# A change to a kernel

A Trainium2 kernel in raw Bass. Each change is traced through the code before it is run; then its result is given, and at the end why.

## The inputs

From the reference program:

~~~python
D_MODEL = 1024
BATCH = 1
SEQ = 256
DEPTH = 1
DEC_BATCH = 8
DEC_SEQ = 4
PAST_LEN = 2048
PAGE_SIZE = 128
LRU_WIDTH = D_MODEL
LRU_HEADS = 16
LRU_HEAD_DIM = LRU_WIDTH // LRU_HEADS
CONV_WIDTH = 4
LRU_C = 8.0
POOL_WIDTH = D_MODEL
POOL_WINDOWS = (2, 4, 8, 16)
POOL_GROUPS = len(POOL_WINDOWS)
POOL_GROUP_DIM = POOL_WIDTH // POOL_GROUPS
POOL_BUF = max(POOL_WINDOWS) - 1
N_EXPERTS = 32
TOP_K = 4
D_EXPERT = D_MODEL
SWIGLU_LIMIT = 7.0
SWIGLU_ALPHA = 1.702
PLE_DIM = 256
EPS = 1e-6
IN_COLS = LRU_WIDTH + POOL_WIDTH + 2 * D_MODEL
kernel_name = "hybrid_rglru_pool_moe_decode_step"
~~~

The reference program's inputs, by name, type and shape:

~~~text
x_prompt: float32 [1, 256, 1024]
x_sample: float32 [8, 4, 1024]
p_prompt: float32 [1, 1, 256, 256]
p_sample: float32 [1, 8, 4, 256]
state_lru_h: float32 [1, 8, 1024]
state_conv: float32 [1, 8, 3, 1024]
state_pool: float32 [1, 8, 15, 1024]
g_mix: float32 [1, 1024]
w_in: float32 [1, 1024, 4096]
conv_w: float32 [1, 4, 1024]
conv_b: float32 [1, 1024]
w_rg_a: float32 [1, 16, 64, 64]
b_rg_a: float32 [1, 1024]
w_rg_x: float32 [1, 16, 64, 64]
b_rg_x: float32 [1, 1024]
lru_lambda: float32 [1, 1024]
pool_w: float32 [1, 4, 256, 256]
pool_scale: float32 [1, 1024]
w_proj_a: float32 [1, 1024, 1024]
w_proj_b: float32 [1, 1024, 1024]
w_out: float32 [1, 1024, 1024]
g_moe: float32 [1, 1024]
w_router: float32 [1, 1024, 32]
b_router: float32 [1, 32]
w_gate_up: float32 [1, 32, 1024, 2048]
b_gate_up: float32 [1, 32, 2048]
w_down: float32 [1, 32, 1024, 1024]
b_down: float32 [1, 32, 1024]
g_ple: float32 [1, 1024]
w_ple_gate: float32 [1, 1024, 1024]
w_ple: float32 [1, 256, 1024]
g_ple_post: float32 [1, 1024]
g_final: float32 [1024]
~~~

## The kernel

This version passes the check below. Parts that the changes do not touch are left out, as marked.

~~~python
from contextlib import ExitStack
import concourse.bass as bass
from concourse import mybir
ALU = mybir.AluOpType
ACT = mybir.ActivationFunctionType
AX = mybir.AxisListType
F32 = mybir.dt.float32
BF16 = mybir.dt.bfloat16
I32 = mybir.dt.int32
U32 = mybir.dt.uint32
P = 128
D = 1024
KC = D // P
SEQ = 256
DB, DS = 8, 4
NTOK = SEQ + DB * DS
TT = 3
# ... lines 18 to 26 left out
NE = 32
TOPK = 4
CAP = 64
PASSES = -(-NTOK // CAP)
NCH = NE * PASSES
# ... lines 32 to 40 left out
CHUNK_BANK = {"gate": 0, "hT": 0, "up": 1, "out": 2}
B_S, B_Y = 3, [4, 5, 6, 7, 3]
B_X = [6, 7]
FIRST_INPUTS = [(("xg", "ahead"), B_X[0]), (("xg", 0), B_X[1]), (("xg", 2), B_X[0]), (("xg", 4), B_X[1])]
# ... lines 45 to 50 stand in the diff
GU_PIECES, PIECES = KC // 2, KC // 2 + 2
QUAD_PIECES = 4 * PIECES
BIAS_PARTS = 3
BIAS_ROWS = BIAS_PARTS * NE
# ... lines 55 to 71 left out
def plan_psum():
    turns, uses = {}, [0] * 8
    ring, at = [0, 1, 2, 7], [0]
    def take(name, bank=None):
# ... lines 76 to 86 left out
    at[0] = 1
# ... lines 88 to 110 left out
    late = [("state", i, h) for i in (2, 0, 1) for h in range(2)] + [("pT", t) for t in range(TT)] \
        + [("ple", t, h) for t in range(TT) for h in range(2)]
    late_uses = [0] * 8
    for i, name in enumerate(late):
        bank = 4 + i % 4
        turns[name] = (bank, uses[bank] + 2 * LATE_QUAD * (2 if bank in B_X else 1) + late_uses[bank])
        late_uses[bank] += 1
    return turns, uses, late_uses
# ... lines 119 to 129 left out
def hybrid_layer(nc, x_prompt, x_sample, p_prompt, p_sample, state_lru_h, state_conv, state_pool,
# ... lines 131 to 135 left out
    turns, bank_uses, late_uses = plan_psum()
    ctx = ExitStack()
    with ctx:
        def sb(name, shape, dt=F32):
            return ctx.enter_context(nc.sbuf_tensor(name, shape, dt))
# ... lines 141 to 143 left out
        ring = sb("ring", [P, SLOTS, KC, 512])
        x_tok = sb("x_tok", [P, TT, D])
        u_tok = sb("u_tok", [P, TT, D])
        work = sb("work", [P, 5, KC * NTOK])
        uT, ya, yb, ga, gb = (work[:, i, :].rearrange("p (c t) -> p c t", c=KC) for i in range(5))
        ident = sb("ident", [P, P])
        before = sb("before", [P, P], BF16)
        ones = sb("ones", [P, P], BF16)
        iota_cap = sb("iota_cap", [P, CAP])
        iota_pass = sb("iota_pass", [P, PASSES])
# ... lines 154 to 160 left out
        wrouter = sb("wrouter", [P, KC, NE])
        brouter = sb("brouter", [P, NE])
        vec = sb("vec", [P, NVEC])
        gain_pairs = sb("gain_pairs", [P, KC])
        lam = carve(12 * KC).rearrange("p (i c) -> p i c", i=12)
        expert_col = sb("expert_col", [P, NE + 1], BF16)
# ... lines 167 to 169 left out
        tails = sb("tails", [P, 2, KC, TAIL])
# ... lines 171 to 174 left out
        stat = sb("stat", [P, 5, 4, TT])
        root_spare = sb("root_spare", [P, TT])
        sig_spare = sb("sig_spare", [P, TT])
        logits = sb("logits", [P, TT, NE])
        top = sb("top", [P, TT, 8])
        topi = sb("topi", [P, TT, 8], U32)
        topf = sb("topf", [P, TT, 8])
        wts = sb("wts", [P, TT, 8])
        chosen = sb("chosen", [P, TT, NE])
        member = sb("member", [P, TT, NE], BF16)
# ... lines 185 to 191 stand in the diff
        flat_x = x_tok[:].rearrange("p t d -> p (t d)")
        xc, r_, i_, a_ = (flat_u[:, k * 2 * XC_W:(k + 1) * 2 * XC_W].rearrange("p (c w) -> p c w", c=2)
                          for k in range(4))
        xb, s1, s2 = (flat_x[:, k * 2 * XB_W:(k + 1) * 2 * XB_W].rearrange("p (c w) -> p c w", c=2)
# ... lines 196 to 204 left out
        xg = flat_w[:, 0:2 * KC * CAP].rearrange("p (i c s) -> p c i s", i=2, c=KC)
# ... lines 206 to 208 left out
        hT = sg.rearrange("p (c s) -> p c s", s=CAP)
# ... lines 210 to 215 left out
        below = sb("below", [P, PASSES])
        iota_slot = sb("iota_slot", [P, CAP])
# ... lines 218 to 226 left out
        sel = [flat_w[:, at:at + 2 * CAP] for at in (4 * W + 2 * D, 4 * W + 2 * D + 2 * CAP, 2 * D)]
# ... lines 228 to 235 left out
        filled = [sem(f"psum_filled{b}") for b in range(8)]
        emptied = [sem(f"psum_emptied{b}") for b in range(8)]
# ... lines 238 to 268 left out
        pick_gu_ready = sem("pick_gu_ready")
        pick_d_ready = sem("pick_d_ready")
# ... lines 271 to 311 left out
        def place(Q, i, q):
            at = PIECES * i + q
            if isinstance(Q, int) and Q == 0 and at < SLOTS:
                return at, 0
            return (at - 1) % SLOTS, Q * (QUAD_PIECES // SLOTS) + (at - 1) // SLOTS
        def piece_rows(Q, i, q):
            if isinstance(Q, int) and Q == 0 and PIECES * i + q == EXTRA:
                return extra_rows
            rows = whole_piece(place(Q, i, q)[0])
# ... lines 321 to 325 left out
        def wait_filled(eng, name):
            bank, turn = turns[name]
            eng.wait_ge(filled[bank], turn + 1)
# ... lines 329 to 334 left out
        def begin_chunk(eng, kind, n):
            bank, turn = chunk_turn(kind, n)
            eng.wait_ge(emptied[bank], turn + bank_uses[bank])
            return bank
        def chunk_filled(eng, kind, n):
            bank, turn = chunk_turn(kind, n)
            eng.wait_ge(filled[bank], turn + (bank_uses[bank] + 1))
            return bank
        def chunk_read(eng, kind, n):
            bank, turn = chunk_turn(kind, n)
# ... lines 345 to 352 stand in the diff
            return m * 2 + (bank_uses[bank] - 1 + (late_uses[bank] if late else 0))
        tail_turns = plan_tail()
        def wait_tail_filled(eng, name):
            bank, turn = tail_turns[name]
# ... lines 357 to 361 left out
        class Chain:
# ... lines 363 to 370 left out
            def link(self, ins):
                self.need(self(ins))
# ... lines 373 to 383 left out
        def _(sp):
            def piece(dst_slot, src):
                return sp.dma_start(ring[:, dst_slot, :, :], src.rearrange("(k p) c -> p k c", p=P))
            def front_piece_used(w, j):
                bank, turn = turns[last_product(w, j)]
                sp.wait_ge(filled[bank], turn + 1)
            for t in range(2):
                sp.dma_start(x_tok[:, t, :], x_prompt[0, P * t:P * t + P, :]).then_inc(x_landed[t], 16)
            sp.dma_start(x_tok[0:32, 2, :], x_sample.rearrange("b t d -> (b t) d")).then_inc(x_landed[2], 16)
            def half_piece(k0):
                rows = FRONT_IN["in"][P * k0:P * k0 + 4 * P, 0:512].rearrange("(k p) c -> p k c", p=P)
                return sp.dma_start(ring[:, FRONT[0][2], k0:k0 + 4, :], rows)
# ... lines 396 to 398 left out
            for w, j, s in FRONT[1:]:
                if (w, j) == ("in", 1):
                    for kind, wg in enumerate((w_rg_a, w_rg_x)):
                        heads = wg[0].rearrange("(c q) i j -> q i c j", q=2)
                        for q in range(2):
                            at = 64 * (q ^ kind)
                            sp.dma_start(gate_a[64 * q:64 * q + 64, :, at:at + 64], heads[q]) \
                                .then_inc(gates_landed, 16)
                    sp.wait_ge(hist_landed, 16 * 3)
                    sp.dma_start(poolw[:], pool_w[0].rearrange("g (k p) c -> p g k c", p=P)).then_inc(small_landed, 16)
                    sp.dma_start(wrouter[:], w_router[0].rearrange("(k p) e -> p k e", p=P)).then_inc(small_landed, 16)
                    sp.dma_start(brouter[:], b_router[0:1, :].partition_broadcast(P)).then_inc(small_landed, 16)
# ... lines 411 to 416 left out
            def piece_used(q, n):
                if q == GU_PIECES - 1 or q == PIECES - 1:
                    chunk_filled(sp, "up" if q < GU_PIECES else "out", n)
                else:
                    sp.wait_ge(piece_used_up[q], n + 1)
            def ring_place_used(quads, at):
                i, q = divmod(at + QUAD_PIECES - SLOTS, PIECES)
                piece_used(q, quads * 4 + i)
            def expert_piece(r, q, e):
                if q < GU_PIECES:
                    src = gu_rows[bass.ds(e * D + 2 * P * q, 2 * P), :].rearrange("(p k) c -> p (k c)", k=2)
                else:
                    src = dn_rows[bass.ds(e * D + 4 * P * (q - GU_PIECES), 4 * P), :] \
                        .rearrange("(p k) c -> p (k c)", k=4)
                sp.dma_start(whole_piece(r), src).then_inc(piece_landed[r], 16)
            def quad_pieces(quads, e0):
                for at in range(QUAD_PIECES):
                    ring_place_used(quads, at)
                    expert_piece((at - 1) % SLOTS, at % PIECES, e0 + at // PIECES)
            def extra_piece():
                i, q = divmod(EXTRA, PIECES)
                sp.wait_ge(bias_cast, BIAS_PARTS)
                sp.wait_ge(merged_ready, KC)
                src = w_gate_up[0, i, 2 * P * q:2 * P * q + 2 * P, :].rearrange("(p k) c -> p k c", k=2)
                for k in range(2):
                    sp.dma_start(extra_rows[k], src[:, k, :]).then_inc(extra_landed, 16)
            wait_filled(sp, ("gate", 3, 3))
            wait_filled(sp, ("pool", PG - 1, 1))
            sp.wait_ge(h_scanned, PG)
            sp.wait_ge(mult_ready, PG)
            wait_read(sp, ("z", 15))
# ... lines 448 to 452 left out
                    front_piece_used(*holder[s])
                expert_piece(at, at % PIECES, at // PIECES)
            for at in range(EXTRA + 1, QUAD_PIECES):
# ... lines 456 to 469 stand in the diff
                             .rearrange("(k p) c -> p k c", p=P)).then_inc(t_landed, 16)
            for t in range(TT):
                sp.wait_ge(y_ready, t + 1)
                dst = y_prompt[0, P * t:P * t + P, :] if t < 2 else y_sample.rearrange("b t d -> (b t) d")
                sp.dma_start(dst, y_tok[0:ROWS[t], t, :]).then_inc(y_stored, 16)
            sp.wait_ge(y_stored, 16 * TT)
        @block.gpsimd
        def _(pool):
# ... lines 478 to 485 left out
            nc.gpsimd.iota(iota_cap[:], pattern=[[1, CAP]], base=0, channel_multiplier=0,
                           allow_small_or_imprecise_dtypes=True).then_inc(consts_set, 1)
            nc.gpsimd.iota(iota_slot[:], pattern=[[1, CAP]], base=1, channel_multiplier=0,
                           allow_small_or_imprecise_dtypes=True).then_inc(consts_set, 1)
            nc.gpsimd.iota(iota_pass[:], pattern=[[CAP, PASSES]], base=0, channel_multiplier=0,
# ... lines 491 to 493 left out
            for dst, src in ((raw_hist[0:DB * PB, :], state_pool[0].rearrange("b t d -> (b t) d")),
                             (raw_hist[DB * PB:P, :], state_lru_h[0]),
                             (raw_conv[0:DB * (CONV - 1), :], state_conv[0].rearrange("b t d -> (b t) d"))):
                pool.dma_start(dst, src).then_inc(hist_landed, 16)
# ... lines 498 to 506 left out
            for i in range(BIAS_PARTS):
                pool.dma_start(bias[NE * i:NE * i + NE, 0:2 * D], b_gate_up[0]).then_inc(bias_landed, 16)
                pool.dma_start(bias[NE * i:NE * i + NE, 2 * D:3 * D], b_down[0]).then_inc(bias_landed, 16)
# ... lines 510 to 528 left out
            for dst, src in stores:
                pool.dma_start(dst, src).then_inc(state_stored, 16)
# ... lines 531 to 543 left out
        def _(pe):
# ... lines 545 to 549 left out
            def turn_block(bank, col, src, rows, width=P):
                return pe.transpose(ps[0:width, bank, col:col + rows], src, ident[0:rows, 0:rows])
            def product(name, pairs, out):
# ... lines 553 to 555 left out
                mm.then_inc(filled[b], 1)
# ... lines 557 to 560 left out
            def channel_block(name, s, c, rhs):
                col = (c % 4) * P
                if name == ("z", z_order()[0]):
# ... lines 564 to 570 left out
                    mm.then_inc(filled[b], 1)
# ... lines 572 to 574 left out
            def column_products(kind, t, rows, weights):
# ... lines 576 to 581 left out
                for k, row in enumerate(rows):
                    if kind == "out":
                        pe.wait_ge(merged_ready, k + 1)
                    for name, w, b in zip(names, weights, banks):
                        mm = pe.matmul(ps[column_half(name), b, :], row, w[k], start=(k == 0),
                                       stop=(k == len(rows) - 1))
                        if k == len(rows) - 1:
                            mm.then_inc(filled[b], 1)
            pe.wait_ge(consts_set, 6)
            def turn_input(c, t):
                b = turns[("uT", c)][0]
                mm = turn_block(b, t * P, x_tok[0:ROWS[t], t, c * P:c * P + P], ROWS[t])
                if t == TT - 1:
                    mm.then_inc(filled[b], 1)
            for t in range(TT):
# ... lines 597 to 599 left out
                if t == 1:
                    pe.wait_ge(vec_landed[0], 16 * len(shares[0]))
                    b = begin("vec0")
                    turn_block(b, 0, raw_vec[0:V_LAM, :], V_LAM).then_inc(filled[b], 1)
# ... lines 604 to 608 left out
            mm.then_inc(filled[b], 1)
# ... lines 610 to 612 left out
            def turn_histories():
                pe.wait_ge(hist_landed, 16 * 3)
                for i in range(3):
# ... lines 616 to 619 left out
                    mm.then_inc(filled[b], 1)
            seen = {0}
            for n, c in enumerate(z_order()):
# ... lines 623 to 627 left out
                if n == 1:
                    pe.wait_ge(vec_landed[1], 16 * len(shares[1]))
                    b = begin("vec1")
                    turn_block(b, 0, raw_vec[0:NVEC, :], NVEC).then_inc(filled[b], 1)
# ... lines 632 to 662 left out
            def turn_residual(t, h):
# ... lines 664 to 667 left out
                mm.then_inc(filled[b], 1)
            logits_bank = begin("logits")
            def router_logits(t):
# ... lines 671 to 678 left out
                mm.then_inc(filled[logits_bank] if t == TILES[-1] else logits_ready, 1)
            def out_block(half, t, ks, b):
# ... lines 681 to 683 left out
                if KC - 1 in ks:
                    mm.then_inc(filled[b], 1)
# ... lines 686 to 709 left out
            tile_ranks(ranks, 0, [2]).then_inc(filled[ranks], 1)
# ... lines 711 to 726 left out
            gather_ahead(range(1, 4)).then_inc(filled[inputs_ahead], 1)
# ... lines 728 to 733 left out
            mm.then_inc(filled[b], 1)
            def turn_state(i, src):
                for h in range(2):
# ... lines 737 to 739 left out
                    mm.then_inc(filled[b], 1)
            def turn_tails():
# ... lines 742 to 745 left out
                for t in range(TT):
# ... lines 747 to 749 left out
                    mm.then_inc(filled[b], 1)
# ... lines 751 to 756 left out
            def half(g):
                return slice(g * CAP, g * CAP + CAP)
            def gather(m, late):
                pe.wait_ge(sel_ready, m + 1)
                for b in B_X:
                    pe.wait_ge(emptied[b], inputs_gathered(b, m, late) - 1)
                    for c in range(4):
                        for t in TILES:
                            mm = gather_block(b, 4 * B_X.index(b) + c, t, t == TILES[0], t == TILES[-1])
                    mm.then_inc(filled[b], 1)
            def turn_hidden(n):
# ... lines 768 to 770 left out
                mm.then_inc(filled[b], 1)
            h_fours = up.rearrange("p (c k) -> p k c", k=4)
            h_blocks = [h_fours[:, k, :] for k in range(4)]
            def begin_sums(kind, n, pick, at):
                b = begin_chunk(pe, kind, n)
                for g in range(2):
                    pe.matmul(ps[half(g), b, :], pick[0:BIAS_ROWS, :],
                              bias_parts[0:BIAS_ROWS, at + 512 * g:at + 512 * g + 512],
                              start=True, stop=False)
            def gather_last_tile(c0):
# ... lines 781 to 783 left out
                mm.then_inc(filled[b], 1)
            def gather_rest():
# ... lines 786 to 789 left out
                mm.then_inc(filled[b], 1)
            def weigh_gate_up(Q, i, m, late):
                first = isinstance(m, int) and m == 0
                for k in range(KC):
                    if first and i == 0 and k == 2:
                        gather_rest()
                    if first and i == 0 and k in (0, 2, 4):
                        wait_read(pe, ("xg", k))
                    elif i % 2 == 0 and k % 4 == 0 and not first:
                        b = B_X[k // 4]
                        pe.wait_ge(emptied[b], inputs_gathered(b, m, late))
                    q = k // 2
                    if k % 2 == 0:
                        rows = piece_rows(Q, i, q)
                        if rows is extra_rows:
                            pe.wait_ge(extra_landed, 32)
                        else:
                            s, turn = place(Q, i, q)
                            pe.wait_ge(piece_landed[s], turn * 16 + 16)
                    for kind, at in (("gate", 0), ("up", D)):
# ... lines 810 to 814 left out
                        if k == KC - 1:
                            mm.then_inc(filled[b], 1)
                    if k % 2 == 1 and k < KC - 1:
                        mm.then_inc(piece_used_up[q], 1)
            def weigh_down(Q, i):
                b = CHUNK_BANK["out"]
                for j in range(2):
                    q = GU_PIECES + j
                    s, turn = place(Q, i, q)
# ... lines 824 to 826 left out
                        for g in range(2):
                            mm = pe.matmul(ps[half(g), b, :], hT[:, 4 * j + k, :],
                                           whole_piece(s)[:, at + 512 * g:at + 512 * g + 512],
                                           start=False, stop=(4 * j + k == KC - 1))
# ... lines 831 to 847 stand in the diff
                    begin_sums("gate", n, pick_gu, 0)
                    begin_sums("up", n, pick_gu, D)
                    if isinstance(n, int) and n == 0:
                        pe.wait_ge(sel_ready, 1)
                        gather_last_tile(0)
                        gather_last_tile(2)
                    weigh_gate_up(Q, i, m, late or (embeds and i == 2))
                    if i % 2 == 0 and not (isinstance(m, int) and m == 0):
                        add_pair(m, late or (embeds and i == 2))
                    if embeds and i == 0:
# ... lines 858 to 864 stand in the diff
                    if i % 2 == 1:
                        pe.wait_ge(sel_w_ready, m + 1)
                        pe.wait_ge(emptied[B_S], m * 2 + bank_uses[B_S])
                        for t in range(TT):
                            mm = pe.transpose(ps[:, B_S, t * P:t * P + P], sel_w[:, t, :], ident[:])
                        mm.then_inc(filled[B_S], 1)
                    pe.wait_ge(pick_d_ready, n + 1)
                    begin_sums("out", n, pick_d[:], 2 * D)
                    chunk_read(pe, "hT", n)
                    weigh_down(Q, i)
# ... lines 875 to 898 stand in the diff
                    for c in range(4):
                        mm = turn_block(b, c * P, x2[0:ROWS[t], t, (4 * h + c) * P:(4 * h + c) * P + P], ROWS[t])
                    mm.then_inc(t_filled[b], 1)
            pe.wait_ge(t_landed, 16 * 4)
# ... lines 903 to 923 left out
        def _(act):
# ... lines 925 to 955 left out
            def lru_gates(p):
                if p:
                    act.wait_ge(h_scanned, p)
                for kind, dst, bias in ((0, r_, V_BRA), (1, i_, V_BRX)):
                    for i in range(2):
                        c = 2 * p + i
                        for q in range(2):
# ... lines 963 to 965 left out
                            ins = nc.scalar.activation(dst[own, i, :], ps[src, b, 0:XC_W], ACT.Sigmoid,
# ... lines 967 to 977 left out
                for i in range(2):
                    last = nc.scalar.activation(r_[:, i, :], r_[:, i, :], ACT.Tanh,
                                                scale=lam[:, 7, 2 * p + i:2 * p + i + 1])
                last.then_inc(decay_ready, 1)
# ... lines 982 to 985 left out
            def lru_out(p):
                act.wait_ge(h_scanned, p + 1)
                for i in range(2):
                    nc.scalar.copy(ya[:, 2 * p + i, 0:SEQ], xc[:, i, 0:SEQ])
                    last = nc.scalar.copy(ya[:, 2 * p + i, SEQ:NTOK].rearrange("p (b t) -> p b t", b=DB),
                                          xc[:, i, SEQ:XC_W].rearrange("p (b w) -> p b w", b=DB)[:, :, CONV - 1:])
                last.then_inc(ya_ready, 1)
# ... lines 993 to 998 left out
            def z_gate(c):
                b = wait_filled(act, ("z", c))
                dst = ga[:, c - 16, :] if c < 24 else gb[:, c - 24, :]
                nc.scalar.activation(dst, ps[:, b, 0:NTOK], ACT.Sigmoid).then_inc(emptied[b], 1)
# ... lines 1003 to 1035 left out
            def keep_channels(t, h):
                b = wait_filled(act, ("xT", t, h))
                dst = uT[:, :, tok(t)] if t != TILES[-1] else xT_last
                nc.scalar.copy(dst[:, 4 * h:4 * h + 4, :],
# ... lines 1040 to 1080 left out
            def keep_tails():
                for h in range(2):
                    wait_filled(act, ("state", 2, h))
                for i in (2, 0, 1):
                    for h in range(2):
                        b = wait_filled(act, ("state", i, h))
                        dst = state_h[:, 512 * h:512 * h + 512] if i == 2 else \
                            state_z[0:TAIL, i, 512 * h:512 * h + 512]
                        nc.scalar.copy(dst, ps[0:TAIL, b, :]).then_inc(emptied[b], 1)
# ... lines 1090 to 1112 left out
            def quad(Q, begins=False, embeds=False):
                for i in range(4):
                    n, m = Q * 4 + i, Q * 2 + i // 2
                    if embeds and i == 2:
                        embedding_squares()
                    chunk_read(act, "gate", n)
                    nc.scalar.activation(sg, gate, ACT.Sigmoid, scale=ALPHA).then_inc(sig_ready, 1)
                    if embeds and i == 0:
                        keep_tails()
                    if embeds and i == 1:
                        keep_embedding()
                    keep_hidden(n)
                    if begins and i == EXTRA // PIECES:
                        copy_residual()
                    if i % 2 == 1:
                        act.wait_ge(filled[B_S], m * 2 + (bank_uses[B_S] + 1))
                        nc.scalar.copy(sel_wT.rearrange("p t s -> p (t s)"), ps[:, B_S, 0:TT * P]) \
                            .then_inc(emptied[B_S], 1)
                    b = chunk_filled(act, "out", n)
                    rows = o_pair[CAP * (i % 2):CAP * (i % 2) + CAP, :]
                    nc.scalar.copy(rows[:, 0:512], ps[0:CAP, b, :])
# ... lines 1134 to 1153 stand in the diff
            act.wait_ge(means[3], 1)
            nc.scalar.activation(stat[:, 3, 2, :], stat[:, 3, 1, :], ACT.Sqrt).then_inc(roots[3], 1)
            act.wait_ge(x2_squared, 1)
            for t in range(TT):
# ... lines 1158 to 1173 left out
        def _(dve):
# ... lines 1175 to 1181 left out
            step.link(V.memset(xa[:].rearrange("p b (c w) -> p (b c) w", c=2)[:, :, 0:CONV - 1], 0.0))
            def mean(g, rows, cols):
                V.tensor_scalar(stat[0:rows, g, 1, cols], stat[0:rows, g, 0, cols], 1.0 / D, EPS,
                                ALU.mult, ALU.add).then_inc(means[g], 1)
            dve.wait_ge(x_landed[1], 16)
            step.link(V.tensor_tensor(u_tok[:, 1, :], x_tok[:, 1, :], x_tok[:, 1, :], ALU.mult))
            step.link(V.tensor_reduce(stat[:, 0, 0, 1:2], u_tok[:, 1, :], AX.X, ALU.add))
# ... lines 1189 to 1205 left out
            for i in range(BIAS_PARTS):
                rows = slice(NE * i, NE * i + NE)
                V.tensor_copy(expert_col[rows, 0:NE], ident[rows, rows])
                V.tensor_copy(expert_col[rows, NE:NE + 1], ident[rows, NE * i:NE * i + 1])
# ... lines 1210 to 1216 left out
            step.link(V.tensor_scalar(L[0], lm, -1.0, None, ALU.mult))
            V.tensor_tensor(L[1], lm, L[0], ALU.max).then_inc(lam_abs, 1)
            step.link(V.tensor_scalar(L[3], L[0], 0.0, None, ALU.max))
            dve.wait_ge(lam_exp, 1)
            step.link(V.tensor_scalar(L[4], L[2], 2.0, None, ALU.add))
            step.link(V.reciprocal(L[5], L[4]))
            step.link(V.tensor_tensor(L[8], L[2], L[5], ALU.mult))
            step.link(V.tensor_tensor(L[9], L[8], L[8], ALU.mult))
            step.link(V.tensor_scalar(L[10], L[9], 1.0 / 17, None, ALU.mult))
            for m in range(15, 1, -2):
                step.link(V.scalar_tensor_tensor(out=L[10], in0=L[10], scalar=1.0 / m, in1=L[9], op0=ALU.add,
                                                 op1=ALU.mult))
            step.link(V.scalar_tensor_tensor(out=L[11], in0=L[10], scalar=1.0, in1=L[8], op0=ALU.add, op1=ALU.mult))
            step.link(V.scalar_tensor_tensor(out=L[11], in0=L[11], scalar=2.0, in1=L[3], op0=ALU.mult, op1=ALU.add))
            V.tensor_scalar(L[6], L[11], -8.0, None, ALU.mult)
            V.tensor_scalar(L[7], L[11], 8.0, None, ALU.mult).then_inc(lam_set, 1)
            def conv(p):
# ... lines 1234 to 1238 left out
                for k in range(CONV):
                    for i in range(2):
# ... lines 1241 to 1243 left out
                        if k == 0:
                            ins = V.tensor_scalar(xc[:, i, :], src, w, vec[:, V_CB + c:V_CB + c + 1],
                                                  ALU.mult, ALU.add)
                        else:
                            step.need(before_[i])
                            ins = V.scalar_tensor_tensor(out=xc[:, i, :], in0=src, scalar=w, in1=xc[:, i, :],
# ... lines 1250 to 1254 left out
            def pooling(g):
                for i in range(2):
                    wait_read(dve, ("z", 8 + 2 * g + i))
                src, dst, spare = xb, s1, s2
                for lev in range(g + 1):
# ... lines 1260 to 1262 left out
                    src, dst, spare = dst, (spare if lev == 0 else src), None
# ... lines 1264 to 1272 left out
                for i in range(2):
                    own = [prompt_samples(t[:, i, :], PB)[1][:, :, PB:] for t in (src, xb)]
                    last = V.scalar_tensor_tensor(out=mixed[:, i, SEQ:].rearrange("p (b t) -> p b t", b=DB),
                                                  in0=own[0], scalar=1.0 / w, in1=own[1],
                                                  op0=ALU.mult, op1=ALU.subtract)
                last.then_inc(mixed_ready, 1)
            def lru(p):
# ... lines 1280 to 1282 left out
                step.link(V.tensor_tensor(sq, flat[0], flat[0], ALU.mult))
                V.scalar_tensor_tensor(out=sq, in0=sq, scalar=1.0, in1=flat[1], op0=ALU.add, op1=ALU.mult) \
# ... lines 1285 to 1291 left out
                step.link(V.memset(r_[:, :, 0:1], 1.0))
                step.link(V.tensor_tensor(flat[2], flat[2], flat[1], ALU.mult))
                step.link(V.tensor_copy(i_[:, :, SEQ:].rearrange("p c (b w) -> p c b w", b=DB)[:, :, :, CONV - 2],
                                        hist_h[:, 2 * p:2 * p + 2, :]))
                for i in range(2):
                    last = V.tensor_tensor_scan(out=xc[:, i, :], data0=a_[:, i, :], data1=i_[:, i, :], initial=0.0,
                                                op0=ALU.mult, op1=ALU.add)
                last.then_inc(h_scanned, 1)
# ... lines 1300 to 1304 left out
            V.tensor_tensor(wrouter[:], wrouter[:], vec[:, V_GMOE:V_GMOE + KC].unsqueeze(2).to_broadcast([P, KC, NE]),
# ... lines 1306 to 1312 left out
            for c in range(KC):
# ... lines 1314 to 1317 left out
                V.tensor_tensor(ga[:, c, :], ga[:, c, :], gb[:, c, :], ALU.add).then_inc(merged_ready, 1)
                if c in (1, 3):
                    i = (c + 1) // 2
                    rows = BIAS_ROWS - NE * i
# ... lines 1322 to 1325 left out
            def turned(dst, bank, t, at):
                return V.tensor_tensor(dst, ps[:, bank, :].rearrange("p (c t) -> p c t", c=4)[:, :, 0:ROWS[t]],
                                       vec[:, at:at + 4].unsqueeze(2).to_broadcast([P, 4, ROWS[t]]), ALU.mult)
# ... lines 1329 to 1334 left out
            def add_out(half, t):
                b = wait_filled(dve, ("out", half, t))
                x_half = x_tok[0:ROWS[t], t, 512 * half:512 * half + 512]
                V.tensor_tensor(x_half, x_half, ps[column_half(("out", half, t)), b, :], ALU.add) \
                    .then_inc(emptied[b], 1)
            def factor_of(t, at):
                dve.wait_ge(roots[1], at + 1)
                step.link(V.reciprocal(stat[0:ROWS[t], 1, 3, t:t + 1], stat[0:ROWS[t], 1, 2, t:t + 1]))
# ... lines 1343 to 1345 left out
            def choose(t, at):
# ... lines 1347 to 1352 left out
                ins = V.scalar_tensor_tensor(out=logits[0:R, t, :], in0=ps[0:R, b, t * NE:t * NE + NE],
                                             scalar=stat[0:R, 1, 3, t:t + 1], in1=brouter[0:R, :],
                                             op0=ALU.mult, op1=ALU.add)
# ... lines 1356 to 1358 left out
                else:
                    step.link(ins)
                step.link(V.max(top[0:R, t, :], logits[0:R, t, :]))
                step.link(V.max_index(topi[0:R, t, :], top[0:R, t, :], logits[0:R, t, :]))
                step.link(V.tensor_copy(topf[0:R, t, :], topi[0:R, t, :]))
                step.link(V.tensor_tensor(onehot[:, t, :, :], iota_cap[:, 0:NE].unsqueeze(1).to_broadcast([P, TOPK, NE]),
                                          topf[:, t, 0:TOPK].unsqueeze(2).to_broadcast([P, TOPK, NE]), ALU.is_equal))
                step.link(V.tensor_reduce(chosen[:, t, :], onehot[:, t, :, :].rearrange("p k e -> p e k"), AX.X,
                                          ALU.add))
                V.tensor_copy(member[:, t, :], chosen[:, t, :]).then_inc(member_ready, 1)
                V.tensor_scalar(wts[0:R, t, 6:7], top[0:R, t, 0:1], -1.0, None, ALU.mult).then_inc(top_ready, 1)
            def column(buf, t, n):
                return buf[:, t, n:n + 1] if isinstance(n, int) else buf[:, t, bass.ds(n, 1)]
            def select_tile(t, n):
                for i in range(2):
                    last = V.tensor_scalar(sel[t][:, CAP * i:CAP * i + CAP], iota_slot[:], column(slot, t, n + i),
                                           stat[:, 1, 3, t:t + 1], ALU.is_equal, ALU.mult)
                return last
            def slots_of(name, tiles):
                b = wait_filled(dve, name)
# ... lines 1379 to 1386 stand in the diff
            add_out(1, 2)
            mean_of(2, 0)
            factor_of(2, 0)
            add_out(0, 0)
# ... lines 1391 to 1397 left out
            step.link(V.tensor_scalar(half_sums[:, 0:1], half_sums[:, 0:1], 1.0 / D, EPS, ALU.mult, ALU.add))
# ... lines 1399 to 1406 left out
            V.tensor_scalar(stat[:, 1, 1, 1:2], half_sums[:, 1:2], 1.0 / D, half_sums[:, 0:1], ALU.mult, ALU.add) \
# ... lines 1408 to 1411 left out
            step.link(slots_of("rank", slice(1, 2)))
# ... lines 1413 to 1416 left out
            for c0 in (0, 2):
                inputs = wait_filled(dve, ("xg", c0))
                for c in (c0, c0 + 1):
                    ins = V.scalar_tensor_tensor(out=xg[:, c, :, :], in0=gathered_block(inputs, c),
# ... lines 1421 to 1433 stand in the diff
                .then_inc(emptied[inputs], 1)
            step.link(V.tensor_scalar(below[0:1, :], iota_pass[0:1, :], passes_f[0:1, 0:1], None, ALU.is_lt))
            step.link(V.tensor_reduce(passes_f[0:1, 1:2], below[0:1, :], AX.X, ALU.add))
            step.link(V.tensor_reduce(passes_f[0:1, 2:3], below[0:1, 1:PASSES], AX.X, ALU.add))
            V.tensor_copy(passes_i[0:1, 0:2], passes_f[0:1, 1:3]).then_inc(passes_ready, 1)
            dve.wait_ge(wts_raw, TT)
            step.link(V.reciprocal(wts[:, :, 5:6], wts[:, :, 4:5]))
            step.link(V.tensor_tensor(wts[:, :, 0:TOPK], wts[:, :, 0:TOPK], wts[:, :, 5:6].to_broadcast([P, TT, TOPK]),
                                      ALU.mult))
            step.link(V.tensor_tensor(weighted, onehot, wts[:, :, 0:TOPK].unsqueeze(3)
                                      .to_broadcast([P, TT, TOPK, NE]), ALU.mult))
            step.link(V.tensor_reduce(comb[:], weighted.rearrange("p t k e -> p t e k"), AX.X, ALU.add))
            def gathered(m, late):
                for h, b in enumerate(B_X):
                    dve.wait_ge(filled[b], inputs_gathered(b, m, late))
                    own = slice(4 * h, 4 * h + 4)
# ... lines 1450 to 1460 stand in the diff
                            ins.then_inc(emptied[bank], 1)
            def scale_embedding():
                dve.wait_ge(g_post_landed, 16)
                dve.wait_ge(roots[2], 1)
                step.link(V.reciprocal(stat[:, 2, 3, :], stat[:, 2, 2, :]))
                for t in range(TT):
                    R = ROWS[t]
# ... lines 1468 to 1484 stand in the diff
                                last = V.tensor_scalar(sel_w[:, t, CAP * q:CAP * q + CAP], iota_slot[:],
                                                       column(slot, t, n + q), column(comb, t, e + q),
                                                       ALU.is_equal, ALU.mult)
                        last.then_inc(sel_w_ready, 1)
                    if embeds and i == 2:
                        dve.wait_ge(squares[2], TT)
                        mean(2, P, slice(0, TT))
                    if embeds and i == 3:
                        scale_embedding()
                    b = chunk_filled(dve, "gate", n)
                    V.tensor_scalar(gate, ps[:, b, :], LIMIT, None, ALU.min).then_inc(emptied[b], 1)
                    dve.wait_ge(sig_ready, n + 1)
                    V.tensor_tensor(gate, gate, sg, ALU.mult).then_inc(swish_ready, 1)
                    b = chunk_filled(dve, "up", n)
                    V.tensor_scalar(up, ps[:, b, :], LIMIT, -LIMIT, ALU.min, ALU.max).then_inc(emptied[b], 1)
                    dve.wait_ge(swish_ready, n + 1)
# ... lines 1501 to 1526 stand in the diff
                    turned(x2T[:, 4 * h:4 * h + 4, tok(t)], b, t, V_GPLE + 4 * h).then_inc(t_emptied[b], 1)
            dve.wait_ge(squares[3], TT)
            mean(3, P, slice(0, TT))
# ... lines 1530 to 1532 left out
            for t in range(TT):
                R = ROWS[t]
                for h in range(2):
# ... lines 1536 to 1538 left out
                    step.link(V.tensor_tensor(s, s, ple[0:R, t, 512 * h:512 * h + 512], ALU.mult))
                    ins = V.tensor_tensor(x_half, x_half, s, ALU.add)
# ... lines 1541 to 1543 left out
                step.link(inverse_root(4, t))
# ... lines 1545 to 1568 left out
~~~

## The check

Each version is built for the chip and then run in the instruction-level simulator with its race detector on. The run must end, and the outputs must be finite and agree with the reference within bounds. A version can fail by a data race, a semaphore race, a deadlock, NaN or inf, wrong values, a read of memory that it has not written, or a refusal by the build. The simulator fills memory that was never written with NaN and refuses most reads of bytes that still belong to an earlier tile.

## Change 1, to the kernel above

~~~diff
--- before.py
+++ after.py
@@ -45,6 +45,7 @@
 PAIRS = NE // 2
 QUADS = NE // 4
 LATE_QUAD = 4
+LAST = NE - 4
 EXTRA = SLOTS
 TILES = [2, 0, 1]
 GATE_LOADS, SMALL_LOADS = 4, 3
@@ -185,7 +186,7 @@
         comb = sb("comb", [P, TT, NE])
         pick_d = sb("pick_d", [P, CAP], BF16)
         pick_gu = sb("pick_gu", [P, CAP], BF16)
-        slot = sb("slot", [P, TT, NCH + 2])
+        slot = sb("slot", [P, TT, NCH + 4])
         passes_f = sb("passes_f", [P, 4])
         passes_i = sb("passes_i", [P, 2], I32)
         flat_u = u_tok[:].rearrange("p t d -> p (t d)")
@@ -345,8 +346,9 @@
             eng.wait_ge(emptied[bank], turn + (bank_uses[bank] + 1))
         def pair_bank(t, h):
             return B_Y[2 * t + h] if t < TT - 1 else B_Y[-1]
-        def sums_before(bank, m, late):
-            return (m * 2 if bank == B_S or bank in B_X else m) + (bank_uses[bank] - 1 + (late_uses[bank] if late else 0))
+        def sums_before(bank, m, late, final=False):
+            return (m * 2 if bank == B_S or bank in B_X else m) + \
+                (bank_uses[bank] - 1 + (late_uses[bank] if late else 0) - (1 if final and bank in B_X else 0))
         def inputs_gathered(bank, m, late):
             if isinstance(m, int) and m == 0:
                 return bank_uses[bank]
@@ -456,14 +458,15 @@
                 i, q = divmod(at - SLOTS - (1 if at <= 2 * SLOTS else 0), PIECES)
                 piece_used(q, i)
                 expert_piece((at - 1) % SLOTS, at % PIECES, at // PIECES)
-            with sp.Fori(0, QUADS - 1) as quads:
+            with sp.Fori(0, QUADS - 2) as quads:
                 quad_pieces(quads, quads * 4 + 4)
             sp.wait_ge(passes_ready, 1)
             more = sp.value_load(passes_i[0:1, 1:2], min_val=0, max_val=PASSES - 1)
             with sp.If(more > 0):
                 with sp.Fori(0, more) as c:
                     with sp.Fori(0, QUADS) as q4:
-                        quad_pieces(c * QUADS + q4 + (QUADS - 1), q4 * 4)
+                        quad_pieces(c * QUADS + q4 + (QUADS - 2), q4 * 4)
+            quad_pieces(more * QUADS + (QUADS - 2), LAST)
             for q in range(4):
                 ring_place_used(more * QUADS + (QUADS - 1), q // 2)
                 sp.dma_start(quarter(q), w_ple_gate[0][256 * q:256 * q + 256, :]
@@ -831,17 +834,17 @@
                     if j == 0:
                         mm.then_inc(piece_used_up[q], 1)
                 mm.then_inc(filled[b], 1)
-            def add_pair(m, late):
+            def add_pair(m, late, final=False):
                 chunk_read(pe, "out", m * 2 - 1)
                 for t in range(TT):
                     for h in range(2):
                         bank = pair_bank(t, h)
-                        pe.wait_ge(emptied[bank], sums_before(bank, m, late))
+                        pe.wait_ge(emptied[bank], sums_before(bank, m, late, final))
                         mm = pe.matmul(ps[column_half(("y", t, h)), bank, :], sel_wT[:, t, 0:ROWS[t]],
                                        o_pair[:, 512 * h:512 * h + 512], start=True, stop=True)
                         if t < TT - 1 or h == 1:
                             mm.then_inc(filled[bank], 1)
-            def quad(Q, late, embeds=False):
+            def quad(Q, late, embeds=False, last=False):
                 for i in range(4):
                     n, m = Q * 4 + i, Q * 2 + i // 2
                     pe.wait_ge(pick_gu_ready, n + 1)
@@ -858,7 +861,7 @@
                         turn_tails()
                     if embeds and i == 1:
                         embed()
-                    if i % 2 == 1:
+                    if i % 2 == 1 and not (last and i == 3):
                         gather(m + 1, late or embeds)
                     pe.wait_ge(hidden_ready, n + 1)
                     turn_hidden(n)
@@ -875,24 +878,25 @@
             pe.wait_ge(bias_cast, BIAS_PARTS)
             quad(0, False)
             pe.wait_ge(passes_ready, 1)
-            passes = pe.value_load(passes_i[0:1, 0:1], min_val=1, max_val=PASSES)
+            more = pe.value_load(passes_i[0:1, 1:2], min_val=0, max_val=PASSES - 1)
             with pe.Fori(1, LATE_QUAD) as Q:
                 quad(Q, False)
             quad(LATE_QUAD, False, embeds=True)
-            with pe.Fori(LATE_QUAD + 1, QUADS) as Q:
+            with pe.Fori(LATE_QUAD + 1, QUADS - 1) as Q:
                 quad(Q, True)
-            with pe.If(passes > 1):
-                with pe.Fori(1, passes) as c:
+            with pe.If(more > 0):
+                with pe.Fori(0, more) as c:
                     with pe.Fori(0, QUADS) as q4:
-                        quad(c * QUADS + q4, True)
-            add_pair(passes * PAIRS, True)
+                        quad(c * QUADS + q4 + (QUADS - 1), True)
+            quad(more * QUADS + (QUADS - 1), True, last=True)
+            add_pair(more * PAIRS + PAIRS, True, final=True)
             def begin_tail(name):
                 bank, turn = tail_turns[name]
                 if turn:
                     pe.wait_ge(t_emptied[bank], turn)
                 return bank
             for bank in B_Y:
-                pe.wait_ge(emptied[bank], sums_before(bank, passes * PAIRS, True) + 1)
+                pe.wait_ge(emptied[bank], sums_before(bank, more * PAIRS + PAIRS, True, final=True) + 1)
             for t in range(TT):
                 for h in range(2):
                     b = begin_tail(("x2T", t, h))
@@ -1134,20 +1138,21 @@
                     nc.scalar.copy(rows[:, 512:1024], ps[CAP:2 * CAP, b, :]).then_inc(emptied[b], 1)
             quad(0, begins=True)
             act.wait_ge(passes_ready, 1)
-            passes = act.value_load(passes_i[0:1, 0:1], min_val=1, max_val=PASSES)
+            more = act.value_load(passes_i[0:1, 1:2], min_val=0, max_val=PASSES - 1)
             with act.Fori(1, LATE_QUAD) as Q:
                 quad(Q)
             quad(LATE_QUAD, embeds=True)
-            with act.Fori(LATE_QUAD + 1, QUADS) as Q:
+            with act.Fori(LATE_QUAD + 1, QUADS - 1) as Q:
                 quad(Q)
-            with act.If(passes > 1):
-                with act.Fori(1, passes) as c:
+            with act.If(more > 0):
+                with act.Fori(0, more) as c:
                     with act.Fori(0, QUADS) as q4:
-                        quad(c * QUADS + q4)
+                        quad(c * QUADS + q4 + (QUADS - 1))
+            quad(more * QUADS + (QUADS - 1))
             for t in range(TT):
                 for h in range(2):
                     bank = pair_bank(t, h)
-                    act.wait_ge(emptied[bank], sums_before(bank, passes * PAIRS, True) + 1)
+                    act.wait_ge(emptied[bank], sums_before(bank, more * PAIRS + PAIRS, True, final=True) + 1)
                 if t:
                     act.wait_ge(squares[3], t)
                 square_sums(3, t, x2[0:ROWS[t], t, :], square_tail)
@@ -1379,8 +1384,10 @@
                 return V.scalar_tensor_tensor(out=slot[:, tiles, 0:NE],
                                               in0=ps[:, b, 0:TT * NE].rearrange("p (t e) -> p t e", t=TT)[:, tiles, :],
                                               scalar=1.0, in1=chosen[:, tiles, :], op0=ALU.add, op1=ALU.mult)
-            def pick_expert(dst, e):
+            def pick_expert(dst, e, scaled=False):
                 col = expert_col[0:BIAS_ROWS, bass.ds(e, 1)] if not isinstance(e, int) else expert_col[0:BIAS_ROWS, e:e + 1]
+                if scaled:
+                    return V.tensor_scalar(dst[0:BIAS_ROWS, :], col.to_broadcast([BIAS_ROWS, CAP]), 1.0, None, ALU.mult)
                 return V.tensor_copy(dst[0:BIAS_ROWS, :], col.to_broadcast([BIAS_ROWS, CAP]))
             pick_expert(pick_gu, 0).then_inc(pick_gu_ready, 1)
             add_out(0, 2)
@@ -1421,13 +1428,16 @@
                                                  scalar=gain_pairs[:, c:c + 1], in1=xg[:, c, :, :],
                                                  op0=ALU.mult, op1=ALU.add)
                 ins.then_inc(emptied[inputs], 1)
-            step.link(V.memset(slot[:, :, NCH:NCH + 2], 0.0))
+            step(V.tensor_copy(slot[:, :, NCH:NCH + 4], slot[:, :, LAST:NE]))
             V.tensor_reduce(passes_f[0:1, 0:1], ps[0:1, b, TT * NE:TT * NE + NE], AX.X, ALU.max) \
                 .then_inc(emptied[b], 1)
             wait_read(dve, "rank")
-            for c in range(1, PASSES):
-                step(V.tensor_scalar(slot[:, :, c * NE:c * NE + NE], slot[:, :, 0:NE], float(-CAP * c), None,
-                                            ALU.add))
+            for c in range(PASSES - 1, 0, -1):
+                at = LAST + NE * (c - 1)
+                first = NE - LAST if c == 1 else 0
+                step.link(V.tensor_scalar(slot[:, :, at + first:at + NE], slot[:, :, first:NE], float(-CAP * c), None,
+                                          ALU.add))
+            step.link(V.tensor_scalar(slot[:, :, LAST:NE], slot[:, :, 0:NE - LAST], float(-CAP), None, ALU.add))
             inputs = wait_filled(dve, ("xg", 4))
             V.tensor_tensor(xg[:, 4:8, :, :], ps[:, inputs, :].rearrange("p (c i s) -> p c i s", c=4, i=2),
                             gain_pairs[:, 4:8].unsqueeze(2).unsqueeze(3).to_broadcast([P, 4, 2, CAP]), ALU.mult) \
@@ -1450,11 +1460,11 @@
                     gains = gain_pairs[:, own].unsqueeze(2).unsqueeze(3).to_broadcast([P, 4, 2, CAP])
                     V.tensor_tensor(xg[:, own, :, :], ps[:, b, :].rearrange("p (c i s) -> p c i s", c=4, i=2), gains,
                                     ALU.mult).then_inc(emptied[b], 1)
-            def add_pair(m, late):
+            def add_pair(m, late, final=False):
                 for t in range(TT):
                     for h in range(2):
                         bank = pair_bank(t, h)
-                        dve.wait_ge(filled[bank], sums_before(bank, m, late) + 1)
+                        dve.wait_ge(filled[bank], sums_before(bank, m, late, final) + 1)
                         x_half = x2[0:ROWS[t], t, 512 * h:512 * h + 512]
                         ins = V.tensor_tensor(x_half, x_half, ps[column_half(("y", t, h)), bank, :], ALU.add)
                         if t < TT - 1 or h == 1:
@@ -1468,17 +1478,19 @@
                     step(V.scalar_tensor_tensor(out=ple[0:R, t, :], in0=ple[0:R, t, :],
                                                 scalar=stat[0:R, 2, 3, t:t + 1], in1=g_post[0:R, :],
                                                 op0=ALU.mult, op1=ALU.mult))
-            def quad(Q, e0, late, embeds=False):
+            def quad(Q, e0, late, embeds=False, ends=False):
                 for i in range(4):
                     n, m, e = Q * 4 + i, Q * 2 + i // 2, e0 + i
                     bank, turn = chunk_turn("out", n)
                     dve.wait_ge(filled[bank], turn + bank_uses[bank])
-                    if i % 2 == 0:
+                    if ends and i >= 2:
+                        pass
+                    elif i % 2 == 0:
                         for t in TILES[:2]:
                             select_tile(t, n + 2)
                     else:
                         select_tile(TILES[-1], n + 1).then_inc(sel_ready, 1)
-                    pick_expert(pick_d[:], e).then_inc(pick_d_ready, 1)
+                    pick_expert(pick_d[:], e, scaled=ends and i >= 2).then_inc(pick_d_ready, 1)
                     if i % 2 == 0:
                         for q in range(2):
                             for t in range(TT):
@@ -1501,26 +1513,30 @@
                     chunk_read(dve, "up", n)
                     V.scalar_tensor_tensor(out=up, in0=up, scalar=1.0, in1=gate, op0=ALU.add, op1=ALU.mult) \
                         .then_inc(hidden_ready, 1)
-                    pick_expert(pick_gu, e + 1).then_inc(pick_gu_ready, 1)
+                    if not (ends and i == 3):
+                        pick_expert(pick_gu, e + 1).then_inc(pick_gu_ready, 1)
                     if i % 2 == 0 and not (isinstance(m, int) and m == 0):
                         if isinstance(m, int) and m == 1:
                             dve.wait_ge(x1_copied, TT)
                         add_pair(m, late or (embeds and i == 2))
-                    if i % 2 == 1:
+                    if i % 2 == 1 and not (ends and i == 3):
                         gathered(m + 1, late or embeds)
             quad(0, 0, False)
             dve.wait_ge(passes_ready, 1)
-            passes = dve.value_load(passes_i[0:1, 0:1], min_val=1, max_val=PASSES)
+            more = dve.value_load(passes_i[0:1, 1:2], min_val=0, max_val=PASSES - 1)
+            step.link(V.tensor_scalar(slot[:, :, bass.ds(more * NE + LAST, NE - LAST)], slot[:, :, NCH:NCH + 4], 0.0, None,
+                                      ALU.add))
             with dve.Fori(1, LATE_QUAD) as Q:
                 quad(Q, Q * 4, False)
             quad(LATE_QUAD, LATE_QUAD * 4, False, embeds=True)
-            with dve.Fori(LATE_QUAD + 1, QUADS) as Q:
+            with dve.Fori(LATE_QUAD + 1, QUADS - 1) as Q:
                 quad(Q, Q * 4, True)
-            with dve.If(passes > 1):
-                with dve.Fori(1, passes) as c:
+            with dve.If(more > 0):
+                with dve.Fori(0, more) as c:
                     with dve.Fori(0, QUADS) as q4:
-                        quad(c * QUADS + q4, q4 * 4, True)
-            add_pair(passes * PAIRS, True)
+                        quad(c * QUADS + q4 + (QUADS - 1), q4 * 4, True)
+            quad(more * QUADS + (QUADS - 1), LAST, True, ends=True)
+            add_pair(more * PAIRS + PAIRS, True, final=True)
             for t in range(TT):
                 for h in range(2):
                     b = wait_tail_filled(dve, ("x2T", t, h))
~~~

### Trace

1. Hunks in order.
 - `LAST = NE - 4` is 28.
 - `slot` grows from `NCH + 2` to `NCH + 4` columns.
 - `sums_before` takes `final`, one less on `B_X` (banks 6, 7).
 - sp: `Fori(0, QUADS - 2)`, the further passes, then `quad_pieces(..., LAST)`.
 - PE: `add_pair` takes `final`; `quad` takes `last` and drops one gather; loops are re-cut; the end waits use `more`.
 - ACT: same re-cut and end wait.
 - DVE: `pick_expert(scaled)`, a new `slot` layout, a restoring write at `bass.ds(more * NE + LAST, 4)`, `ends` dropping two selections, one `pick_gu` and one `gathered`.

2. Constants. NTOK = 256 + 32 = 288, PASSES = 5, NCH = 160, QUADS = 8, PAIRS = 16, `more` is 0 to 4. `slot` grows 3 * 2 * 4 = 24 bytes per partition, which is small.

3. Work order. Chunks 0..27 are experts 0..27 of pass 0. Chunk 28 + 32*(c-1) + e is expert e of pass c, for c = 1..more. Chunks 28 + 32*more onward are experts 28..31 of pass 0. Every (expert, pass) pair appears once, and the total is 32*(more + 1), as before.

4. Do the `slot` columns match? The copy saves 28:32 into 160:164. c = 4 writes 124:156, c = 3 writes 92:124, c = 2 writes 60:92, all from 0:32. c = 1 has `at` 28 and `first` 4, so 32:60 comes from 4:32. Then 28:32 comes from 0:4. No instruction overlaps its own input. The copy is only `step(...)`, but the loop's `step.link` instructions complete before 28:32 is overwritten, so its read is done. The restoring write covers 28:32 at more = 0, 92:96 at more = 2 and 156:160 at more = 4, never touching 160:164. Columns agree with step 3.

5. Does the copy read `slot` too early? The last printed writer is `step.link(slots_of("rank", slice(1, 2)))`, which is waited for. The writers of the other tiles stand in lines left out. The Trainium skill's Vector page warns that a same-engine read after write needs a semaphore; here the link gives it for the printed writer.

6. The dropped `memset` link: did later code lean on it? `below` reads `passes_f[0:1, 0:1]`, whose reduce increments `emptied[b]`, and `wait_read(dve, "rank")` waits for that. No printed reader loses its cover.

7. The restoring write comes after `quad(0, ...)`. Quad 0 reads columns up to n + 3 = 5 only, so 28:32 is not yet consumed. It is linked, and the first affected read is `select_tile(t, n + 2)` in quad 6, i = 2, n = 26, column 28. At more = 0 this holds pass 0 of expert 28. Its input 160:164 was written under that name in step 4.

8. End of selection. With more = 0 the last quad has n = 28..31. i = 0 selects 30 and 31 for two tiles, and i = 1 selects `n + 1` = 30 and 31 for the last tile. i = 2, 3 select nothing. `sel_ready` reaches 16. PE gather(15) at i = 1 waits 16, and gather(16) is dropped together with `gathered(16)`. With more = 4 the highest selection is 158 and 159, inside 164.

9. Bank counts. For pair m, banks 6 and 7 see one gather and one sum, hence `m * 2`. The final call has m = 16 at more = 0. The ordinary formula assumes gather(16) already filled the bank; it did not, so `final` subtracts one. Banks 4 and 5 count m, and bank 3 counts the selection transpose plus the sum; neither lost a use. PE, DVE and ACT all pass `final=True`, and the end waits add one for the DVE read. Fill and empty counts meet.

10. `pick_gu_ready`: one initial increment plus one per chunk except the final one gives 32 at more = 0. PE waits n + 1 = 32 at n = 31, so this closes. `pick_d_ready` still gets one per chunk, and its writer still waits for the previous "out" fill.

11. sp: at more = 0 the loop trips are 0..5 for experts 4..27, then `quad_pieces(6, 28)` for 28..31. The ending wait uses `more * 8 + 7`, unchanged. With more = 1, indices 6..13 carry experts 0..31 and index 14 carries 28..31; PE uses Q = 7..14, then 15. The orders agree.

12. Does `pick_gu` follow the new order? After quad 6, `pick_expert(pick_gu, e + 1)` picks 28. At more = 0 the next chunk is expert 28: right. At more > 0 it is expert 0 of pass 1, so its gate/up bias is expert 28's. After the last repeated quad, e + 1 = 32, the column holding expert 0's pattern, while the next chunk is expert 28. So for more > 0 two chunks carry a wrong bias, including all the first-pass tokens of expert 28. `pick_d` uses `e` directly and stays right.

13. Is more > 0 reached? `below` counts the passes whose offset lies under the fullest expert's load, so more > 0 needs an expert with over 64 of 288 tokens. The average is 288 * 4 / 32 = 36. Near-independent choices spread by about 5.6, so 65 is some five deviations away. The drawn weights and router bias are not printed, so skew cannot be excluded.

14. New operands. The scaled pick is `tensor_scalar` with a bf16 SBUF input and output times 1.0, exact for 0 and 1. The dynamic `slot` write is fp32, SBUF to SBUF, on DVE. Both are ordinary Vector operands, and the range 28..160 is in bounds.

15. Whether a left-out line still names `passes` cannot be settled. Weighing: counts, buffers and order hold on the printed lines. The one fault found is the bias at the two joints, which gives finite wrong values and only when an expert exceeds 64 tokens. At the likely more = 0 the riskiest new access is the restoring write to 28:32, closed by its `step.link` ahead of quad 6. The forecast is a pass, with wrong values as the main alternative.

Verdict before the run: it passes the check (chance of passing: 76 in 100).

### Result

The version passed the check. It also gave the right result on a Trainium2 chip.

## Why change 1 passed

A near version deadlocked:

~~~text
DeadlockException: Deadlock detected!
simulate(): machine quiescent with 9 timeline(s) still parked — deadlock:
  Core 0: PE waits for DVE, DVE waits for PE.
  The program has branches, so an instruction said to be still to come may never run.
  Core 0: PE is stuck at I-1866 (EventSemaphore, just before kernel.py:718): sel_ready (Sem169) is 2 and must be >= 3. DVE I-6169 (TensorScalarPtr, kernel.py:1379) would add 1, but comes 44 instructions after I-7483, where DVE is stuck; 4 more instructions would add to it.
[cut]
~~~

From that version to this one (the hunks that bear on the fault; 6 others are left out):

~~~diff
--- before.py
+++ after.py
@@ -1477,10 +1479,10 @@
                                                 scalar=stat[0:R, 2, 3, t:t + 1], in1=g_post[0:R, :],
                                                 op0=ALU.mult, op1=ALU.mult))
-            def quad(Q, e0, late, embeds=False, last=False):
+            def quad(Q, e0, late, embeds=False, ends=False):
                 for i in range(4):
                     n, m, e = Q * 4 + i, Q * 2 + i // 2, e0 + i
                     bank, turn = chunk_turn("out", n)
                     dve.wait_ge(filled[bank], turn + bank_uses[bank])
-                    if last and i >= 2:
+                    if ends and i >= 2:
                         pass
                     elif i % 2 == 0:
@@ -1489,5 +1491,5 @@
                     else:
                         select_tile(TILES[-1], n + 1).then_inc(sel_ready, 1)
-                    pick_expert(pick_d[:], e).then_inc(pick_d_ready, 1)
+                    pick_expert(pick_d[:], e, scaled=ends and i >= 2).then_inc(pick_d_ready, 1)
                     if i % 2 == 0:
                         for q in range(2):
@@ -1512,5 +1514,5 @@
                     V.scalar_tensor_tensor(out=up, in0=up, scalar=1.0, in1=gate, op0=ALU.add, op1=ALU.mult) \
                         .then_inc(hidden_ready, 1)
-                    if not (last and i == 3):
+                    if not (ends and i == 3):
                         pick_expert(pick_gu, e + 1).then_inc(pick_gu_ready, 1)
                     if i % 2 == 0 and not (isinstance(m, int) and m == 0):
@@ -1518,10 +1520,10 @@
                             dve.wait_ge(x1_copied, TT)
                         add_pair(m, late or (embeds and i == 2))
-                    if i % 2 == 1 and not (last and i == 3):
+                    if i % 2 == 1 and not (ends and i == 3):
                         gathered(m + 1, late or embeds)
             quad(0, 0, False)
             dve.wait_ge(passes_ready, 1)
-            passes = dve.value_load(passes_i[0:1, 0:1], min_val=1, max_val=PASSES)
-            step.link(V.tensor_scalar(slot[:, :, bass.ds(passes * NE - (NE - LAST), NE - LAST)], slot[:, :, NCH:NCH + 4], 0.0, None,
+            more = dve.value_load(passes_i[0:1, 1:2], min_val=0, max_val=PASSES - 1)
+            step.link(V.tensor_scalar(slot[:, :, bass.ds(more * NE + LAST, NE - LAST)], slot[:, :, NCH:NCH + 4], 0.0, None,
                                       ALU.add))
             with dve.Fori(1, LATE_QUAD) as Q:
@@ -1530,10 +1532,10 @@
             with dve.Fori(LATE_QUAD + 1, QUADS - 1) as Q:
                 quad(Q, Q * 4, True)
-            with dve.If(passes > 1):
-                with dve.Fori(1, passes) as c:
+            with dve.If(more > 0):
+                with dve.Fori(0, more) as c:
                     with dve.Fori(0, QUADS) as q4:
-                        quad(c * QUADS + q4 - 1, q4 * 4, True)
-            quad(passes * QUADS - 1, LAST, True, last=True)
-            add_pair(passes * PAIRS, True, final=True)
+                        quad(c * QUADS + q4 + (QUADS - 1), q4 * 4, True)
+            quad(more * QUADS + (QUADS - 1), LAST, True, ends=True)
+            add_pair(more * PAIRS + PAIRS, True, final=True)
             for t in range(TT):
                 for h in range(2):
~~~

The easiest break was a flag lost inside DVE's `quad`. Its body rebinds a name in the selection block: `last = V.tensor_scalar(sel_w[:, t, CAP * q:CAP * q + CAP], ...)`. This version calls the parameter `ends`, so the rebinding leaves the flag alone.

In the near version the parameter was `last=False`. In quad 0, i = 0 turned it into an instruction object, evidently truthy. At i = 2 and 3 `if last and i >= 2: pass` then applied, so `select_tile(TILES[-1], n + 1).then_inc(sel_ready, 1)` was never emitted for pair 2. `sel_ready` had 1 from the setup and 1 from i = 1. PE's `gather(2)` waits for 3.

That is the message: `sel_ready (Sem169) is 2 and must be >= 3`. The increment it names likely stands in the next quad at i = 1, behind DVE's wait for an "out" sum that PE never makes. One emission in each of the five later `quad` calls fits "4 more instructions". The rule comes from the code and Python's name binding. PE's `quad` keeps `last`, but its printed lines never assign it.

With the flag intact, the dropped selections, gather and `gathered` match, and `final` takes one off banks 6 and 7. The change from `passes` to `more` is not what the message shows.

The trace in hindsight. The forecast was right. Steps 8 to 10 decided it: `sel_ready` reaches 16, `gather(15)` needs 16, and the `final` offset matches the dropped gather. Step 8's "i = 2, 3 select nothing" took the flag as given and never asked whether the body assigns that name, which is where the near version broke. Steps 5 and 15 rested on left-out lines; the pass settles that no missing name or early `slot` read occurred in the run. The fault that step 12 found stands in this passing version: with `more` > 0, `pick_expert(pick_gu, e + 1)` gives expert 28's bias to expert 0 of pass 1, and expert 0's to expert 28. Whether any run had `more` > 0 is not shown, so that doubt and step 13's estimate stay open.

To carry over. When a change adds a flag parameter to a Python builder function, check that its body never assigns that name, above all inside a loop that tests the flag again on a later trip.
